# A change to a kernel

A Trainium2 kernel in raw Bass. Each change is traced through the code before it is run; then its result is given, and at the end why.

## The inputs

From the reference program:

~~~python
D_MODEL = 1024
BATCH = 1
SEQ = 256
DEPTH = 2
N_HEADS = 16
QK_NOPE_DIM = 64
QK_ROPE_DIM = 32
QK_DIM = QK_NOPE_DIM + QK_ROPE_DIM
V_HEAD_DIM = 64
Q_LORA_RANK = 384
KV_LORA_RANK = 256
ROPE_THETA = 10000.0
Q_BLOCK = 128
HYENA_WIDTH = 1024
HYENA_ORDER = 2
SHORT_CONV_WIDTH = 3
FILTER_EMB_DIM = 33
FILTER_HIDDEN = 64
DECAY_TARGET = 1e-2
FAST_DECAY_PCT = 0.3
SLOW_DECAY_PCT = 1.5
N_EXPERTS = 16
EC_CAPACITY_FACTOR = 2
EXPERT_FF = 1408
N_BRANCHES = 2
RMS_EPS = 1e-6
COL_Q = 0
COL_KV = COL_Q + Q_LORA_RANK
COL_KROPE = COL_KV + KV_LORA_RANK
COL_HYENA = COL_KROPE + QK_ROPE_DIM
COL_GATE = COL_HYENA + (HYENA_ORDER + 1) * HYENA_WIDTH
IN_COLS = COL_GATE + N_BRANCHES * D_MODEL
kernel_name = "hybrid_mla_hyena_ec_moe_encoder"
~~~

The reference program's inputs, by name, type and shape:

~~~text
x: float32 [1, 256, 1024]
norm1_w: float32 [2, 1024]
w_in: float32 [2, 1024, 5792]
q_a_norm_w: float32 [2, 384]
w_q_b: float32 [2, 384, 1536]
kv_a_norm_w: float32 [2, 256]
w_kv_b: float32 [2, 256, 2048]
q_norm_w: float32 [2, 96]
k_norm_w: float32 [2, 96]
short_conv_w: float32 [2, 3, 3072]
short_conv_b: float32 [2, 3072]
filt_w1: float32 [2, 33, 64]
filt_b1: float32 [2, 64]
filt_freq1: float32 [2, 64]
filt_w2: float32 [2, 64, 64]
filt_b2: float32 [2, 64]
filt_freq2: float32 [2, 64]
filt_w3: float32 [2, 64, 2048]
filt_skip: float32 [2, 2, 1024]
w_attn_branch: float32 [2, 1024, 1024]
w_hyena_branch: float32 [2, 1024, 1024]
w_out: float32 [2, 1024, 1024]
norm2_w: float32 [2, 1024]
router_w: float32 [2, 1024, 16]
expert_w_gate: float32 [2, 16, 1024, 1408]
expert_w_up: float32 [2, 16, 1024, 1408]
expert_w_down: float32 [2, 16, 1408, 1024]
~~~

## The kernel

This version passes the check below. Parts that the changes do not touch are left out, as marked.

~~~python
from contextlib import ExitStack
import concourse.bass as bass
from concourse import mybir
F32 = mybir.dt.float32
ALU = mybir.AluOpType
ACT = mybir.ActivationFunctionType
AX = mybir.AxisListType
ds = bass.ds
P = 128
D, S, DEPTH = 1024, 256, 2
SB, DB = S // P, D // P
NH, NOPE, ROPE, VD = 16, 64, 32, 64
QK = NOPE + ROPE
# ... lines 14 to 18 left out
CAP = 2 * S // E
GROUP = P // CAP
NG = E // GROUP
CT = P // CAP
FB = 3
FT = FB * P
# ... lines 25 to 29 left out
HW = 512
QC = 256
# ... lines 32 to 49 left out
SCR = NF_TILES * D + A_COLS - REGION
# ... lines 51 to 63 left out
C_ID = 0
# ... lines 65 to 82 left out
V_CW = V_KVA + KVB
# ... lines 84 to 87 left out
W_N2, W_RT = 0, DB
EP = 32
W_N = DB + DB * EP
def build(nc, x, vecs, fvecs, qkw_in, consts_in, decay_in, w_lat, w_q_b, units_in,
          filt12, filt3, filt3_next, w_ga, w_gbu, w_down, w_down_last, out):
    with ExitStack() as ctx:
# ... lines 94 to 102 left out
        xt = sb("x", SB * D)
        xnT_t = sb("xnT", DB * S)
# ... lines 105 to 108 left out
        fvec = sb("fvec", W_N)
        qkw = sb("qkw", 2 * QK)
        small = sb("small", 344)
        ps_t = ctx.enter_context(nc.psum_tensor("ps", [P, 8, 512], F32))
        def bank(b, n=512, off=0, rows=P, row0=0):
            return ps_t[row0:row0 + rows, b, off:off + n]
        ident = cst[:, C_ID:C_ID + P]
        x3 = xt[:, :].rearrange("p (b d) -> p b d", b=SB)
        xnT = xnT_t[:, :].rearrange("p (i s) -> p i s", i=DB)
        xn2 = xnT_t[:, :].rearrange("p (b d) -> p b d", b=SB)
        uT = uT_t[:, :].rearrange("p (c s) -> p c s", s=S)
        aT = aT_t[:, :].rearrange("p (i s) -> p i s", s=S)
# ... lines 121 to 123 left out
        k0 = SB * NH * QK
        k4 = R[:, k0:2 * k0].rearrange("p (b h c) -> p b h c", b=SB, h=NH)
        v_t = R[:, 2 * k0:2 * k0 + SB * D].rearrange("p (b c) -> p b c", b=SB)
# ... lines 127 to 129 left out
        h1T = (R[0:64, 10688:10688 + S], xnT_t[0:64, 960:960 + S])
        rr = (R[0:64, 10944:10944 + 768], xnT_t[0:64, 192:960])
        habs = (R[:, 10688:11712], xnT_t[:, 1024:2048])
# ... lines 133 to 142 left out
        hflt = ([W[:, i * 1024:(i + 1) * 1024].rearrange("p (b c) -> p b c", b=SB) for i in range(2)],
                [spec[1][:, 1, 0:SB, HW:D], xnT_t[:, 0:1024].rearrange("p (b c) -> p b c", b=SB)])
# ... lines 145 to 151 left out
        mT = uT_t[:, 2048:4096].rearrange("p (i s) -> p i s", s=S)
# ... lines 153 to 158 left out
        pick = uT_t[:, SCR + 2560 + FT:SCR + 2816 + FT].rearrange("p (b c) -> p b c", b=SB)
# ... lines 160 to 167 left out
        n1 = small[:, 0:4]
        lr = small[:, 4:12]
        r2 = small[:, 340:344]
        ssqk = small[:, 12:76]
        rqk = small[:, 76:140]
        kr = small[:, 140:204].rearrange("p (b t c) -> p b t c", b=SB, t=2)
        krA = small[:, 204:268].rearrange("p (b t c) -> p b t c", b=SB, t=2)
        kss = small[:, 268:270]
        nmax = small[:, 270:274]
        rsum = small[:, 274:278]
# ... lines 178 to 183 stand in the diff
        qsq_rows = uT_t[:, 3072:6144].rearrange("p (r c) -> p r c", c=QK)
        ksq_rows = aT_t[:, :].rearrange("p (r c) -> p r c", c=NOPE)
        pos_flat = late[:, FT + 48:FT + 48 + SB * E]
        sg = [ring[:, M1AT + i * 512:M1AT + (i + 1) * 512] for i in range(3)]
# ... lines 188 to 197 left out
        def unit8(L, n):
            return unit(L, n).rearrange("p (i c) -> p i c", i=DB)
        def second_home(L, e):
            return e % 2 == 1 or (L < DEPTH - 1 and e == E - 2)
        wg_a = (ring[:, GBU:2 * SLOT], region[:, NF_TILES * D:NF_TILES * D + A_COLS])
# ... lines 203 to 205 left out
        wd = R[:, 0:NF_TILES * D].rearrange("p (r d) -> p r d", r=NF_TILES)
        wd_last = R[:, 0:NF_TILES * D].rearrange("p (c r d) -> p c r d", c=D // QC, r=NF_TILES)
        names = """one_dve half_dve consts_in dft_in vec_in fvec_in qkw_in filt_in decay_in wqb_in filt3_in wgbu_in wga_third_in wga_last_in wu_tail_in out_done
        norm1_rms r_dve r2_dve xT_psum xw_dve xw_act r_psum xnT_dve lat_psum lat_rms lat_ready latT_psum latT_dve latT_act
        filt_psum arg_dve sin_act q_psum q_act kv_psum kv_dve ksq_act qkss_dve qkrms_act qw_pool kw_pool rqk_dve qkr_pool qkw_scaled qk_ready
        proj_psum conv_act conv_dve
        qkT_psum qkT_act score_psum max_dve exp_act p_dve pT_psum pT_dve pv_psum oT_act
# ... lines 213 to 219 stand in the diff
        s = {n: sem(n) for n in names}
        x_in = [sem(f"x_in{t}") for t in range(SB)]
        wlat_in = [sem(f"wlat_in{k}") for k in range(2)]
        wd_in = [sem(f"wd_in{b}") for b in range(5)]
# ... lines 224 to 227 left out
        def _(sp):
            for L in range(DEPTH):
                def unit_is_used(n):
                    if n == 0:
                        sp.wait_ge(s["kv_psum"], (L + 1) * 8)
                    elif n < 7:
                        sp.wait_ge(s["proj_psum"], L * 24 + 4 * n)
                    elif n < 11:
                        sp.wait_ge(s["gate_psum"], L * 8 + (4 if n < 9 else 8))
# ... lines 237 to 243 stand in the diff
                else:
                    sp.wait_ge(s["h_dve"], (L + 1) * 4)
                sp.wait_ge(s["up_done"], L * E + FREE)
                for k in range(2):
# ... lines 248 to 260 left out
                sp.wait_ge(s["xs_dve"], L * NG * 4 + FREE)
                sp.dma_start(fvec[:, :], fvecs[L]).then_inc(s["fvec_in"], 16)
# ... lines 263 to 273 left out
                def load_gate_a_second(c0, c1):
                    cols = slice(c0 - NF_TILES * D, c1 - NF_TILES * D)
# ... lines 276 to 283 left out
                def load_down(e):
                    sp.dma_start(R[:, 0:NF_TILES * D], w_down[L * E + e]).then_inc(wd_in[0], 16)
                def load_down_block(e, b, arrived):
                    cols = slice(CT * D * b, CT * D * b + len(TILES[b]) * D)
# ... lines 288 to 322 left out
                load_gate_a_second(NF_TILES * D, 12 * 1024)
                load_gate_a_second(REGION + 2048, REGION + SCR)
                sp.wait_ge(s["lgT_psum"], (L + 1) * SB)
                load_gate_a_second(12 * 1024 + SPARE, REGION - 3072)
                sp.wait_ge(s["xn2_act"], (L + 1) * SB)
# ... lines 328 to 358 left out
            for k, cols in enumerate((slice(0, 2 * QC), slice(2 * QC, 3 * QC), slice(3 * QC, D))):
                sp.wait_ge(s["x_dve"], DEPTH * E * 4 + X_FREE - 2 + k)
                sp.dma_start(out[0, :, cols].rearrange("(b p) d -> p b d", p=P), x3[:, :, cols]).then_inc(s["out_done"], 16)
            sp.wait_ge(s["out_done"], 48)
        @block.gpsimd
        def _(pool):
            def sum_of_halves(L):
                for it in range(4):
                    pool.wait_ge(s["habs_act"], L * 4 + it + 1)
                    nc.gpsimd.tensor_tensor(habs[L][:, 0:HW], habs[L][:, 0:HW], habs[L][:, HW:2 * HW],
                                            ALU.add).then_inc(s["habs_pool"], 1)
            for L in range(DEPTH):
# ... lines 371 to 382 left out
                pool.drain()
# ... lines 384 to 396 left out
        def _(pe):
            mm = nc.tensor.matmul
            tp = nc.tensor.transpose
# ... lines 400 to 406 left out
            def filter_hidden(L, k):
# ... lines 408 to 412 left out
                else:
                    pe.wait_ge(s["consts_in"], 16)
                    pe.wait_ge(s["sin_act"], 2 * L + 1)
                    mm(bank(7, S), w12[L][:, 64:64 + P], h1T[L], start=True, stop=True).then_inc(s["filt_psum"], 1)
# ... lines 417 to 473 left out
            for L in range(DEPTH):
# ... lines 475 to 622 left out
                def z_transposed(it):
# ... lines 624 to 631 left out
                    for par in range(2):
                        for j in range(4):
                            m = tp(bank(par, P, j * P), uT[:, 4 * c + j, par::2], ident)
                    m.then_inc(s["zT_psum"], 1)
                def to_spectrum(it):
# ... lines 637 to 643 left out
                    for f in range(2):
                        for par in range(2):
                            m = mm(bank(2 * f + par, rows=NK), basis(par, f), z_t[:, c, par], start=True, stop=True)
                        m.then_inc(s["zf_psum"], 1)
                def from_spectrum(it):
# ... lines 649 to 651 left out
                    for j in range(4):
                        for par in range(2):
                            for f in range(2):
                                a = C_IF + (2 * par + f) * P
                                m = mm(bank(5 + j // 2, P, (j % 2) * S + par * P), yf[:, 2 * par + f, j * P:(j + 1) * P],
# ... lines 657 to 659 left out
                def branch(i, g):
# ... lines 661 to 670 left out
                    for k in range(DB):
                        m = mm(bank(2 * (i % 2) + 1, S, g * S), unit8(L, n)[:, k, j * P:(j + 1) * P],
                               (uT if g else aT)[:, k], start=k == 0, stop=k == DB - 1)
# ... lines 674 to 727 left out
                def w_out(t, c, k0, k1):
                    if t == 0 and k0 == 0:
                        unit_arrived(L, 15 + c)
                    for k in range(k0, k1):
                        if t == 0 and c == 0 and k == DB - 1:
                            pe.wait_ge(s["merged_dve"], (L + 1) * 8)
                        m = mm(bank(4 + 2 * t + c), mT[:, k, t * P:(t + 1) * P], unit8(L, 15 + c)[:, k],
# ... lines 735 to 755 stand in the diff
                       start=True, stop=True).then_inc(s["lg_psum"], 1)
                pe.wait_ge(s["merged_dve"], L * 8 + 7)
                pe.wait_ge(s["consts_in"], 16)
                w_out(0, 0, 0, DB)
                w_out(0, 1, 0, DB)
# ... lines 761 to 778 stand in the diff
                    t, c = k // 2, k % 2
                    return mm(bank(4 + k), ident, x3[:, t, c * HW:(c + 1) * HW], start=True, stop=False)
                held(0)
                busy(3)
                pe.wait_ge(s["aff_dve"], (L + 1) * SB)
                for t in range(SB):
                    m = tp(bank(0, P, t * P, rows=E), aff[:, t], ident)
# ... lines 786 to 792 left out
                for t in range(SB):
                    m = tp(bank(1, E, t * E), work[:, t * P:(t + 1) * P], ident[0:E, 0:E])
                m.then_inc(s["leftT_psum"], 1)
                busy(1)
                pe.wait_ge(s["dft_in"], 16)
                pe.wait_ge(s["picked_dve"], L + 1)
                tri = cst[:, C_TRI:C_TRI + P]
                mm(bank(0, SB * E, S), tri, picked, start=True, stop=False)
                mm(bank(0, E, S + E), ones.to_broadcast([P, P]), picked[:, 0:E], start=False,
# ... lines 802 to 808 stand in the diff
                    def picked_rows(b):
                        if b >= 2:
# ... lines 811 to 816 stand in the diff
                    picked_rows(0)
                    picked_rows(1)
                    if g:
                        picked_rows(2)
                        picked_rows(3)
                    for q in range(GROUP):
                        e = g * GROUP + q
                        n = L * E + e
                        def product(b, w, i):
                            for j in range(CT):
# ... lines 827 to 829 left out
                                m = mm(bank(b, QW[j], rows=CAP, row0=CAP * j), xs[:, i, q * CAP:(q + 1) * CAP],
# ... lines 831 to 842 left out
                        if L == DEPTH - 1 and last and q == GROUP - 1:
                            pe.wait_ge(s["wga_last_in"], 16)
                        pe.wait_ge(s["sil_act"], n + FREE)
                        for i in range(DB):
# ... lines 847 to 849 left out
                            if q == 0 and i % 2 == 0:
                                pe.wait_ge(s["xs_dve"], 4 * (L * NG + g) + i // 2 + 1 + FREE)
# ... lines 852 to 860 left out
                        for i in range(1, DB):
                            if last and q == GROUP - 1 and i == UP_TAIL:
# ... lines 863 to 872 left out
                        for t in range(SB):
                            m = tp(bank(0 if e < HELD else 4, P, t * P), gsel[:, t], ident)
                        m.then_inc(s["gselT_psum"], 1)
                        pe.wait_ge(s["hid_dve"], n + 1 + FREE)
                        for b in range(FB):
                            r = CAP * len(TILES[b])
                            m = tp(bank(1 if e < HELD else 5, r, b * P), hid_e[0:r, b * P:(b + 1) * P], ident[0:r, 0:r])
                        m.then_inc(s["hT_psum"], 1)
                        if last and L < DEPTH - 1:
                            filter_ahead(L + 1, ahead[1], n)
                            if q < GROUP - 1:
# ... lines 884 to 888 left out
                        if last and q == GROUP - 1:
# ... lines 890 to 893 left out
                        for b in range(FB):
                            for c in range(2):
                                for j in range(len(TILES[b])):
                                    m = mm(bank(c, rows=CAP, row0=CAP * j),
# ... lines 898 to 911 left out
                def to_tokens(n, k, t, c):
                    if n - L * E < HELD:
                        mm(bank(4 + k), gselT[:, t * P:(t + 1) * P], o_sb[:, c * 512:(c + 1) * 512],
# ... lines 915 to 917 left out
                    mm(bank(6 + k % 2), gselT[:, t * P:(t + 1) * P], o_sb[:, c * 512:(c + 1) * 512],
                       start=True, stop=True).then_inc(s["y2_psum"], 1)
                def last_output(n):
                    def tiles(c, r0, r1):
                        for r in range(r0, r1):
                            b, j = r // CT, r % CT
                            m = mm(bank(5 - c % 2, QC, rows=CAP, row0=CAP * j), hT[:, b * P + CAP * j:b * P + CAP * (j + 1)],
# ... lines 925 to 967 left out
        def _(act):
            af = nc.scalar.activation
            def conv(L, b):
                ch = uT_block(b)
                act.wait_ge(s["proj_psum"], L * 24 + b + 1)
                af(uT[:, ch], bank(b % 2, S), ACT.Identity, bias=vec[:, V_CB + ch:V_CB + ch + 1],
                   scale=vec[:, V_CW + 24 + ch:V_CW + 25 + ch]).then_inc(s["conv_act"], 1)
# ... lines 975 to 982 left out
            for L in range(DEPTH):
# ... lines 984 to 1003 left out
                act.drain()
                af(n1[:, 2:4], n1[:, 0:2], ACT.Sqrt, bias=eps, scale=1.0 / D).then_inc(s["norm1_rms"], 1)
# ... lines 1006 to 1011 left out
                def hidden_sine(M, k):
                    act.wait_ge(s["arg_dve"], 2 * M + k + 1)
                    if k == 0:
                        m = af(h1T[M], rr[M][:, 2 * S:3 * S], ACT.Sin)
                    elif M > 0:
                        for n in range(2):
                            m = af(h2T[M][64 * n:64 * (n + 1)], rr[M][:, 2 * S:3 * S], ACT.Sin)
                    else:
                        for t in range(SB):
                            m = af(h2T[M][64 * t:64 * (t + 1)], rr[M][:, 2 * S + t * P:2 * S + (t + 1) * P], ACT.Sin)
                    m.then_inc(s["sin_act"], 1)
                def abs_h(M, it):
# ... lines 1024 to 1026 left out
                    af(habs[M].rearrange("p (b c) -> p b c", b=SB), hflt[M][it % 2], ACT.Abs).then_inc(s["habs_act"], 1)
                def odd_filter(M, it, banks):
                    n, c = it // 2, it % 2
                    for f in range(2):
                        act.wait_ge(s["dft_psum"], M * 8 + 2 * it + f + 1)
                        af(spec[M][0:NK, n, 2 + f, c * HW:(c + 1) * HW], bank(banks[f] + 1, rows=NK),
                           ACT.Copy).then_inc(s["hodd_act"], 1)
# ... lines 1034 to 1037 left out
                for t in range(SB):
                    af(uT_t[:, t * KSC:t * KSC + QR], bank(4 + 2 * t, QR), ACT.Square, accum_out=lr[:, t:t + 1])
                    af(uT_t[:, t * KSC + QR:t * KSC + QR + KVR], bank(5 + 2 * t, KVR), ACT.Square,
                       accum_out=lr[:, 2 + t:3 + t])
                act.wait_ge(s["r2_dve"], L + 1)
                act.drain()
                for k in range(4):
                    m = af(lr[:, 4 + k:5 + k], lr[:, k:k + 1], ACT.Sqrt, bias=eps, scale=r2[:, k:k + 1])
# ... lines 1046 to 1048 left out
                af(latT[:, 2], bank(3, S), ACT.Copy, scale=vec[:, V_QA + 2:V_QA + 3])
                af(latT[:, 3], bank(3, S, S), ACT.Copy, scale=vec[:, V_KVA:V_KVA + 1]).then_inc(s["latT_act"], 1)
# ... lines 1051 to 1054 left out
                for g in range(6):
                    t, c = g // 3, g % 3
                    act.wait_ge(s["q_psum"], L * 6 + g + 1)
                    af(qsq_flat[:, g * 512:(g + 1) * 512], bank((3 + g) % 7), ACT.Square)
                    af(q_t[:, t, c * 512:(c + 1) * 512], bank((3 + g) % 7), ACT.Copy).then_inc(s["q_act"], 1)
                    if L == 0 and g == 3:
                        hidden_sine(0, 1)
                for t in range(SB):
                    act.wait_ge(s["kv_dve"], L * 8 + 4 * t + 2)
                    af(ksq[:, t], k4[:, t, :, 0:NOPE], ACT.Square).then_inc(s["ksq_act"], 1)
# ... lines 1065 to 1067 left out
                af(rqk[:, :], ssqk[:, :], ACT.Sqrt, bias=eps, scale=1.0 / QK).then_inc(s["qkrms_act"], 1)
# ... lines 1069 to 1071 left out
                for h in range(NH + 1):
                    if h < NH:
                        act.wait_ge(s["qkT_psum"], L * NH + h + 1)
                        af(qkT[0:QK, h % 2], bank(2, rows=QK), ACT.Copy).then_inc(s["qkT_act"], 1)
                        act.wait_ge(s["max_dve"], L * NH + h + 1)
                        for t in range(SB):
                            c = 2 * (h % 2) + t
                            m = af(p_t[:, h % 2, t], bank(3 + h % 2, S, t * S), ACT.Exp, bias=nmax[:, c:c + 1],
                                   accum_out=rsum[:, c:c + 1])
                        m.then_inc(s["exp_act"], 1)
                        conv(L, next(blocks))
                    if h >= 1 and h % 2 == 0:
                        g = h - 1
                        act.wait_ge(s["pv_psum"], L * (NH // 2) + g // 2 + 1)
                        af(aT[:, g // 2], bank(7, S), ACT.Copy).then_inc(s["oT_act"], 1)
                def sigmoids(i, dst, b):
                    act.wait_ge(s["gate_psum"], L * 8 + i + 1)
                    af(dst, bank(b), ACT.Sigmoid).then_inc(s["sig_act"], 1)
                sigmoids(0, sg[0], 2)
                def z_out(it):
                    act.wait_ge(s["zT_psum"], L * 4 + it + 1)
                    for par in range(2):
                        m = af(z_t[:, it % 2, par], bank(par), ACT.Copy)
                    m.then_inc(s["z_act"], 1)
                def odd_z(it):
                    if it >= 1:
                        act.wait_ge(s["prod_dve"], L * 4 + it)
                    for f in range(2):
                        act.wait_ge(s["zf_psum"], L * 8 + 2 * it + f + 1)
                        af(ab[:, 2 + f], bank(2 * f + 1, rows=NK), ACT.Copy).then_inc(s["odd_act"], 1)
# ... lines 1102 to 1116 left out
                odd_z(2)
                sigmoids(4, sg[4], 7)
                z_out(3)
                sigmoids(5, sg[5], 7)
                odd_z(3)
# ... lines 1122 to 1131 stand in the diff
                def root(t):
                    af(n2[:, 2 + t:3 + t], n2b[:, t:t + 1], ACT.Sqrt, bias=n2[:, 2 + t:3 + t],
                       scale=1.0 / D).then_inc(s["norm2_rms"], 1)
                def scaled_copies(t, b):
                    act.wait_ge(s["xn2T_psum"], L * 8 + 4 * t + b + 1)
                    for i in (2 * b, 2 * b + 1):
                        m = af(aT[:, i, t * P:(t + 1) * P], bank(b, P, (i % 2) * S + t * P), ACT.Copy,
                               scale=fvec[:, W_N2 + i:W_N2 + i + 1])
                    m.then_inc(s["xn2T_act"], 1)
                def normed(t):
                    act.wait_ge(s["n2_dve"], L * SB + t + 1)
                    af(xn2[:, t], x3[:, t], ACT.Copy, scale=n2[:, t:t + 1]).then_inc(s["xn2_act"], 1)
                load_sqrt_table()
                squares(0, 0)
                act.wait_ge(s["fvec_in"], 16 * (L + 1))
                mean_of_first(0)
                squares(0, 1)
                root(0)
                scaled_copies(0, 1)
                scaled_copies(0, 3)
                normed(0)
# ... lines 1153 to 1161 stand in the diff
                       scale=n2[:, t:t + 1], accum_out=lmax[:, 2 + t:3 + t]).then_inc(s["lexp_act"], 1)
                normed(1)
                def filter_ahead(M, k):
                    if k < 2:
                        hidden_sine(M, k)
# ... lines 1167 to 1171 left out
                def expert(e, last, ahead=(), held=False):
# ... lines 1173 to 1175 left out
                    af(sil[:, 0:2 * P], bank(2, 2 * P), ACT.Silu)
                    af(sil[0:ROWS_LAST, 2 * P:FT], bank(2, P, 2 * P, rows=ROWS_LAST),
# ... lines 1178 to 1185 left out
                    af(gselT, bank(0 if held else 4, S), ACT.Copy).then_inc(s["gselT_act"], 1)
                    if ahead:
                        filter_ahead(L + 1, ahead[1])
                    if last:
                        act.wait_ge(s["o_quarter_psum"], L * 3 + 1)
                        af(o_sb[:, 0:QC], bank(5, QC), ACT.Copy).then_inc(s["o_first_act"], 1)
# ... lines 1192 to 1194 left out
                        af(o_sb[:, 3 * QC:D], bank(4, QC), ACT.Copy).then_inc(s["o_act"], 1)
                    else:
                        act.wait_ge(s["o_psum"], n + 1 + FREE)
                        af(o_sb[:, 0:512], bank(0), ACT.Copy).then_inc(s["o_act"], 1)
# ... lines 1199 to 1215 left out
        def _(dve):
            tt, ts, stt = nc.vector.tensor_tensor, nc.vector.tensor_scalar, nc.vector.scalar_tensor_tensor
            recip, copy, reduce = nc.vector.reciprocal, nc.vector.tensor_copy, nc.vector.tensor_reduce
            def conv(L, b):
# ... lines 1220 to 1222 left out
                stt(uT[:, ch, 1:S], bank(pb, S - 1), vec[:, V_CW + ch:V_CW + ch + 1], uT[:, ch, 1:S],
                    ALU.mult, ALU.add)
                dve.drain()
                stt(uT[:, ch, 0:S - 1], bank(pb, S - 1, 1), vec[:, V_CW + 48 + ch:V_CW + 49 + ch],
                    uT[:, ch, 0:S - 1], ALU.mult, ALU.add).then_inc(s["conv_dve"], 1)
            def sine_argument(L, k):
# ... lines 1229 to 1231 left out
                ts(a, bank(7, S, rows=64), vec[0:64, c:c + 1], vec[0:64, c + 1:c + 2], ALU.add, ALU.mult)
                dve.drain()
                ts(turns, a, 1.0 / TWO_PI, ROUND, ALU.mult, ALU.add)
                dve.drain()
                ts(turns, turns, ROUND, None, ALU.subtract)
                dve.drain()
                src = a
                for part in TWO_PI_PARTS:
                    stt(rest, turns, -part, src, ALU.mult, ALU.add)
                    dve.drain()
                    src = rest
                ts(rest, rest, PI_BELOW, -PI_BELOW, ALU.min, ALU.max).then_inc(s["arg_dve"], 1)
            def decayed(L, it):
# ... lines 1245 to 1251 left out
                for t in range(SB):
                    m = tt(hflt[L][c][:, t], bank(t), decay[L][:, t, c * HW:(c + 1) * HW], ALU.mult)
                m.then_inc(s["h_dve"], 1)
            def filter_parts(L, it, banks, sums):
                n, c = it // 2, it % 2
                cs = slice(c * HW, (c + 1) * HW)
                for f in range(2):
                    dve.wait_ge(s["hodd_act"], L * 8 + 2 * it + f + 1)
                    even, odd = bank(banks[f], rows=NK), spec[L][0:NK, n, 2 + f, cs]
                    tt(spec[L][0:NK, n, f, cs], even, odd, ALU.add)
                    tt(odd, even, odd, ALU.subtract).then_inc(s["spec_dve"], 1)
# ... lines 1263 to 1265 left out
                dve.drain()
                recip(hinv[:, k:k + 4], hsum[:, k:k + 4])
                tt(hskip[:, k:k + 4], hsum[:, k:k + 4], vec[:, V_SKIP + k:V_SKIP + k + 4], ALU.mult)
                dve.drain()
# ... lines 1270 to 1279 left out
            def rope(T, A, B, cos, sin, swap=None):
# ... lines 1281 to 1283 left out
                dve.drain()
                tt(T[:, :, 0], A[:, :, 0], B[:, :, 0], ALU.subtract)
                tt(T[:, :, 1], A[:, :, 1], B[:, :, 1], ALU.add)
            nc.vector.memset(small[:, 338:339], 1.0).then_inc(s["one_dve"], 1)
# ... lines 1288 to 1291 left out
            for L in range(DEPTH):
# ... lines 1293 to 1299 left out
                dve.drain()
# ... lines 1301 to 1309 left out
                dve.drain()
                lr_kt = lr[:, 0:4].rearrange("p (k t) -> p k t", t=SB)
                tt(lr_kt, lr_kt, n1[:, 0:2].unsqueeze(1).to_broadcast([P, 2, SB]), ALU.mult)
                dve.drain()
# ... lines 1314 to 1323 left out
                ts(latT[:, 4], bank(4, S), vec[:, V_KVA + 1:V_KVA + 2], None, ALU.mult).then_inc(s["latT_dve"], 1)
# ... lines 1325 to 1329 left out
                ts(qkw[:, 0:QK], qkw[:, 0:QK], QK ** -0.5, None, ALU.mult).then_inc(s["qkw_scaled"], 1)
# ... lines 1331 to 1336 left out
                dve.drain()
                reduce(kss, krA2, AX.X, ALU.add)
                dve.drain()
# ... lines 1340 to 1361 left out
                dve.drain()
# ... lines 1363 to 1368 left out
                dve.drain()
                for t in range(SB):
                    conv(L, 2 + 2 * t)
                    rk = rqk[:, 32 + 16 * t:48 + 16 * t]
                    if t == 0:
# ... lines 1374 to 1376 left out
                        tt(k4[:, 0, :, 0:NOPE], k4[:, 0, :, 0:NOPE], rk.unsqueeze(2).to_broadcast([P, NH, NOPE]),
                           ALU.mult)
                    conv(L, 3 + 2 * t)
                    tt(k4[:, t, :, NOPE:QK], kr2[:, t].unsqueeze(1).to_broadcast([P, NH, ROPE]),
# ... lines 1381 to 1386 left out
                    dve.drain()
# ... lines 1388 to 1391 left out
                for h in range(NH + 1):
                    g = h - 1
                    if h >= 1:
# ... lines 1395 to 1397 left out
                        dve.drain()
                        for t in range(SB):
                            m = ts(p_t[:, g % 2, t], p_t[:, g % 2, t], rsum[:, c + t:c + t + 1], None, ALU.mult)
# ... lines 1401 to 1419 left out
                def sums(it):
                    dve.drain()
                    for f in range(2):
                        dve.wait_ge(s["odd_act"], L * 8 + 2 * it + f + 1)
                        even, odd = bank(2 * f, rows=NK), ab[:, 2 + f]
                        tt(ab[:, f], even, odd, ALU.add)
                        tt(odd, even, odd, ALU.subtract).then_inc(s["b_dve"], 1)
                def products(it):
                    n, c = it // 2, it % 2
                    filt = spec[L][0:NK, n, :, c * HW:(c + 1) * HW]
                    by_part = [t.rearrange("p (k f) c -> p f k c", f=2) for t in (filt, ab, terms)]
                    filt_f, ab_f, terms_f = [[t[:, f] for f in range(2)] for t in by_part]
                    dve.drain()
                    tt(terms[:, :], ab[:, :], filt, ALU.mult)
                    dve.drain()
                    for f in range(2):
                        tt(ab_f[f], ab_f[f], filt_f[1 - f], ALU.mult)
                    dve.drain()
                    tt(terms_f[0], terms_f[0], terms_f[1], ALU.subtract)
                    dve.drain()
                    tt(terms_f[1], ab_f[0], ab_f[1], ALU.add).then_inc(s["prod_dve"], 1)
                def spectrum(it):
                    dve.drain()
                    if it >= 1:
                        dve.wait_ge(s["y_psum"], L * 8 + 2 * it)
                    for par, op in enumerate((ALU.add, ALU.subtract)):
                        m = tt(yf[:, 2 * par:2 * par + 2], terms[:, 0:2], terms[:, 2:4], op)
                    m.then_inc(s["yf_dve"], 1)
                def gate_z(it):
                    n, c = it // 2, it % 2
                    for jj in range(2):
                        dve.wait_ge(s["y_psum"], L * 8 + 2 * it + jj + 1)
                        b0 = 4 * c + 2 * jj
                        for r in range(2):
                            k = n * DB + b0 + r
                            in_time = uT[:, b0 + r].rearrange("p (m two) -> p m two", two=2)
                            stt(in_time, in_time, hskip[:, k:k + 1],
                                bank(5 + jj, S, r * S).rearrange("p (two m) -> p m two", two=2), ALU.mult, ALU.add)
                        dve.drain()
# ... lines 1459 to 1479 left out
                for i in range(DB):
                    dve.wait_ge(s["sig_act"], L * 8 + i + 1)
                    dve.wait_ge(s["branch_psum"], L * 8 + i + 1)
                    gm = gm_t[:, i % 2]
                    tt(gm, sg[i], bank(2 * (i % 2) + 1), ALU.mult)
                    dve.drain()
# ... lines 1486 to 1494 stand in the diff
                        m = ts(aT[:, i, t * P:(t + 1) * P], bank(b, P, (i % 2) * S + t * P),
                               fvec[:, W_N2 + i:W_N2 + i + 1], None, ALU.mult)
                    m.then_inc(s["xn2T_dve"], 1)
                def logits_by_k(t):
                    dve.wait_ge(s["lgT_psum"], L * SB + t + 1)
                    copy(lgT[:, t * P:(t + 1) * P], bank(4, P, t * P)).then_inc(s["lgT_dve"], 1)
                def inverse_norm(t):
                    dve.wait_ge(s["norm2_rms"], L * SB + t + 1)
                    recip(n2[:, t:t + 1], n2[:, 2 + t:3 + t]).then_inc(s["n2_dve"], 1)
                def largest(t):
                    dve.wait_ge(s["lg_psum"], L * SB + t + 1)
                    reduce(lmax[:, t:t + 1], bank(5 + t, E, t * E), AX.X, ALU.max, negate=True)
                    dve.drain()
                    tt(lmax[:, t:t + 1], lmax[:, t:t + 1], n2[:, t:t + 1], ALU.mult).then_inc(s["lmax_dve"], 1)
                def affinities(t):
                    dve.wait_ge(s["lexp_act"], L * SB + t + 1)
                    recip(lmax[:, 2 + t:3 + t], lmax[:, 2 + t:3 + t])
                    dve.drain()
                    ts(aff[:, t], aff[:, t], lmax[:, 2 + t:3 + t], None, ALU.mult).then_inc(s["aff_dve"], 1)
                dve.wait_ge(s["fvec_in"], 16 * (L + 1))
                x_mid(0)
                x_mid(1)
                x_mid(2)
                scaled_copies(0, 0)
                scaled_copies(0, 2)
# ... lines 1520 to 1528 stand in the diff
                affinities(0)
                affinities(1)
                dve.wait_ge(s["affT_psum"], L + 1)
                left = bank(0, S, rows=E)
                for _ in range(CAP // 8):
                    nc.vector.max(top8, left)
                    dve.drain()
                    m = nc.vector.match_replace(work, top8, left, -1.0)
                    dve.drain()
                    left = work
                m.then_inc(s["left_dve"], 1)
                dve.wait_ge(s["leftT_psum"], L + 1)
                ts(picked, bank(1, SB * E), 0.0, None, ALU.is_lt).then_inc(s["picked_dve"], 1)
                dve.wait_ge(s["rank_psum"], L + 1)
                dve.drain()
                tt(pos_flat, picked, bank(0, SB * E, S), ALU.mult)
# ... lines 1545 to 1555 stand in the diff
                               fvec[:, W_N2 + 2 * b:W_N2 + 2 * b + 2].unsqueeze(2).to_broadcast([P, 2, P]),
                               ALU.mult).then_inc(s["xs_dve"], 1)
                    for q in range(GROUP):
                        e = g * GROUP + q
                        n = L * E + e
                        for t in range(SB):
                            m = ts(gsel[:, t], cst[:, C_IOTA:C_IOTA + P], pos[:, t, ds(e, 1)],
                                   aff[:, t, ds(e, 1)], ALU.is_equal, ALU.mult)
# ... lines 1564 to 1568 left out
                        tt(hid_e[:, 0:2 * P], sil[:, 0:2 * P], bank(3, 2 * P), ALU.mult)
                        tt(hid_e[0:ROWS_LAST, 2 * P:FT], sil[0:ROWS_LAST, 2 * P:FT],
# ... lines 1571 to 1576 left out
                        if last and q == GROUP - 1:
# ... lines 1578 to 1581 left out
                        for k in range(4):
# ... lines 1583 to 1586 left out
                            xc = x3[:, t, c * 512:(c + 1) * 512]
                            if held:
                                copy(xc, bank(4 + k)).then_inc(s["x_dve"], HELD)
                            else:
                                tt(xc, xc, bank(6 + k % 2), ALU.add).then_inc(s["x_dve"], 1)
                def last_output(n):
                    def added(c):
                        dve.wait_ge(s["y2_psum"], n * 4 + c + 1)
                        xc = x3[:, :, c * QC:(c + 1) * QC]
                        tt(xc, xc, bank(6 + c % 2).rearrange("p (t c) -> p t c", t=SB), ALU.add).then_inc(s["x_dve"], 1)
# ... lines 1597 to 1604 left out
                with dve.Fori(1, NG - 1) as g:
                    group(g, False)
                group(NG - 1, True)
def constants():
# ... lines 1609 to 1640 left out
    delta = np.abs(np.linspace(low, high, D, dtype=f32))
    decay = np.exp(-tau[:, None] * delta[None]).astype(f32)
    decay = np.ascontiguousarray(decay[half_order].reshape(SB, P, D).transpose(1, 0, 2))
    return c, decay
def kernel(**inputs):
# ... lines 1646 to 1656 left out
    small = np.zeros((DEPTH, P, 4), np.float32)
    for i, name in enumerate(("filt_b1", "filt_freq1", "filt_b2", "filt_freq2")):
        small[:, 0:64, i] = a[name]
    vecs = np.concatenate([cols(a["norm1_w"]), cols(a["q_a_norm_w"]), cols(a["kv_a_norm_w"]),
                           cols(a["short_conv_w"].reshape(DEPTH, -1)), cols(a["short_conv_b"]),
                           cols(a["filt_skip"].reshape(DEPTH, -1)), small], 2)
# ... lines 1663 to 1706 left out
~~~

## The check

Each version is built for the chip and then run in the instruction-level simulator with its race detector on. The run must end, and the outputs must be finite and agree with the reference within bounds. A version can fail by a data race, a semaphore race, a deadlock, NaN or inf, wrong values, a read of memory that it has not written, or a refusal by the build. The simulator fills memory that was never written with NaN and refuses most reads of bytes that still belong to an earlier tile.

## Change 1, to the kernel above

~~~diff
--- before.py
+++ after.py
@@ -178,6 +178,7 @@
         n2 = small[:, 278:282]
         lmax = small[:, 282:286]
         kt = small[:, 286:288]
+        n2c = small[:, 286:287]
         n2b = small[:, 336:338]
         hsum, hinv, hskip = small[:, 288:304], small[:, 304:320], small[:, 320:336]
         krB = uT_t[:, 2600:2664].rearrange("p (b t c) -> p b t c", b=SB, t=2)
@@ -213,7 +214,7 @@
         f3_psum h_dve habs_act habs_pool dft_psum hsum_psum hodd_act spec_dve
         zT_psum z_act zf_psum odd_act b_dve prod_dve yf_dve y_psum post_dve
         gate_psum branch_psum sig_act merged_dve
-        wout_psum xmid_dve n2_dve norm2_rms xn2_act xn2T_psum xn2T_dve xn2T_act lgT_psum lgT_dve lg_psum lmax_dve lexp_act
+        wout_psum xmid_dve n2_dve norm2_rms xn2_act xn2T_psum xn2T_dve xn2T_act xn2T_last_dve lgT_psum lgT_dve lg_psum lmax_dve lexp_act
         aff_dve affT_psum left_dve leftT_psum picked_dve rank_psum x_held_psum wu_x_in
         pick_dve xs_psum xs_dve gsel_dve gselT_psum gselT_act gate_rows gate_a gate_done up_done sil_act hid_dve hT_psum hT_dve
         o_quarter_psum o_psum o_act o_first_act o_dve o_second_dve y2_psum x_dve""".split()
@@ -237,7 +238,7 @@
                     elif n < 15:
                         sp.wait_ge(s["branch_psum"], L * 8 + (4 if n < 13 else 8))
                     else:
-                        sp.wait_ge(s["wout_psum"], L * 4 + (3 if n == 15 else 4))
+                        sp.wait_ge(s["wout_psum"], L * 5 + (3 if n == 15 else 5))
                 if L == 0:
                     for t in range(SB):
                         sp.dma_start(x3[:, t], x[0, t * P:(t + 1) * P]).then_inc(x_in[t], 16)
@@ -735,21 +736,37 @@
                                start=k == 0, stop=k == DB - 1)
                     if k1 == DB:
                         m.then_inc(s["wout_psum"], 1)
+                def w_out_last(h, k0, k1):
+                    for k in range(k0, k1):
+                        m = mm(bank(7 - h, S), mT[:, k, P:2 * P], unit8(L, 16)[:, k, h * S:(h + 1) * S],
+                               start=k == 0, stop=k == DB - 1)
+                    if k1 == DB:
+                        m.then_inc(s["wout_psum"], 1)
+                def last_transposed(h):
+                    pe.wait_ge(s["xmid_dve"], L * 5 + 4 + h)
+                    for i in (4 + 2 * h, 5 + 2 * h):
+                        dst = bank(2, P) if i == 7 else bank(2 + h, P, i % 2 * S + P)
+                        m = tp(dst, x3[:, 1, i * P:(i + 1) * P], ident)
+                    m.then_inc(s["xn2T_psum"], 1)
                 def x_transposed(t, c):
-                    pe.wait_ge(s["xmid_dve"], L * 4 + 2 * t + c + 1)
+                    pe.wait_ge(s["xmid_dve"], L * 5 + 2 * t + c + 1)
                     for b in (2 * c, 2 * c + 1):
                         for i in (2 * b, 2 * b + 1):
                             m = tp(bank(b, P, i % 2 * S + t * P), x3[:, t, i * P:(i + 1) * P], ident)
                         m.then_inc(s["xn2T_psum"], 1)
-                def logits_by_k(t):
-                    for i in range(DB):
+                def logits_by_k(t, i0, i1):
+                    for i in range(i0, i1):
                         if i % 4 == 0:
                             pe.wait_ge(s["xn2T_dve"], 4 * L + 2 * t + 1 + i // 4)
+                        if i == 0 or (i == 4 and t == 0) or (i == 6 and t == 1):
                             pe.wait_ge(s["xn2T_act"], 4 * L + 2 * t + 1 + i // 4)
+                        if i == 7 and t == 1:
+                            pe.wait_ge(s["xn2T_last_dve"], L + 1)
                         m = mm(bank(4, P, t * P, rows=EP, row0=EP * (i % 4)),
                                fvec[:, W_RT + i * EP:W_RT + (i + 1) * EP], aT[:, i, t * P:(t + 1) * P],
                                start=i < 4, stop=i >= 4)
-                    m.then_inc(s["lgT_psum"], 1)
+                    if i1 == DB:
+                        m.then_inc(s["lgT_psum"], 1)
                 def logits(t):
                     pe.wait_ge(s["lgT_dve"], 2 * L + t + 1)
                     mm(bank(5 + t, E, t * E), lgT[:, t * P:(t + 1) * P], cst[:, C_SUM:C_SUM + E],
@@ -761,18 +778,22 @@
                 w_out(1, 0, 0, DB)
                 x_transposed(0, 0)
                 x_transposed(0, 1)
-                w_out(1, 1, 0, 3)
+                w_out_last(0, 0, 4)
                 pe.wait_ge(s["fvec_in"], 16 * (L + 1))
-                logits_by_k(0)
+                logits_by_k(0, 0, DB)
                 x_transposed(1, 0)
-                w_out(1, 1, 3, 6)
+                w_out_last(0, 4, DB)
                 logits(0)
-                w_out(1, 1, 6, DB)
-                x_transposed(1, 1)
+                w_out_last(1, 0, 4)
+                last_transposed(0)
+                w_out_last(1, 4, 6)
+                logits_by_k(1, 0, 6)
+                w_out_last(1, 6, DB)
+                last_transposed(1)
                 def busy(count):
                     for _ in range(count):
                         mm(bank(3, P), ident, ident, start=True, stop=True)
-                logits_by_k(1)
+                logits_by_k(1, 6, DB)
                 busy(1)
                 logits(1)
                 def held(k):
@@ -802,7 +823,6 @@
                    stop=True).then_inc(s["rank_psum"], 1)
                 busy(4)
                 def group(g, last):
-                    pe.wait_ge(s["pick_dve"], L * NG + g + 1)
                     pe.wait_ge(s["xn2_act"], (L + 1) * SB)
                     pe.wait_ge(s["o_act"], L * E + g * GROUP + FREE)
                     pe.wait_ge(s["o_dve"], L * E + g * GROUP + FREE)
@@ -811,6 +831,8 @@
                             pe.wait_ge(s["xs_dve"], 4 * (L * NG + g) + b - 1 + FREE)
                         for i in (2 * b, 2 * b + 1):
                             for t in range(SB):
+                                if i == 0:
+                                    pe.wait_ge(s["pick_dve"], 2 * (L * NG + g) + t + 1)
                                 m = mm(bank(b % 2, P, (i % 2) * P), xn2[:, t, i * P:(i + 1) * P], pick[:, t],
                                        start=t == 0, stop=t == SB - 1)
                         m.then_inc(s["xs_psum"], 1)
@@ -1122,10 +1144,21 @@
                 for i in range(6, DB):
                     sigmoids(i, sg[i], 7)
                 def squares(t, c):
-                    act.wait_ge(s["xmid_dve"], L * 4 + 2 * t + c + 1)
+                    act.wait_ge(s["xmid_dve"], L * 5 + 2 * t + c + 1)
                     af(xnT_t[:, D + c * HW:D + (c + 1) * HW], x3[:, t, c * HW:(c + 1) * HW], ACT.Square,
                        accum_out=(n2, n2b)[c][:, t:t + 1])
                     act.drain()
+                def last_squares(h):
+                    act.wait_ge(s["xmid_dve"], L * 5 + 4 + h)
+                    af(xnT_t[:, D + HW + h * S:D + HW + (h + 1) * S], x3[:, 1, HW + h * S:HW + (h + 1) * S], ACT.Square,
+                       accum_out=(n2c, n2b[:, 1:2])[h])
+                    act.drain()
+                def mean_of_third_quarter():
+                    af(n2[:, 3:4], n2c, ACT.Identity, bias=n2[:, 3:4], scale=1.0 / D)
+                    act.drain()
+                def last_copy():
+                    act.wait_ge(s["xn2T_psum"], L * 8 + 8)
+                    af(aT[:, 6, P:S], bank(3, P, P), ACT.Copy, scale=fvec[:, W_N2 + 6:W_N2 + 7]).then_inc(s["xn2T_act"], 1)
                 def mean_of_first(t):
                     af(n2[:, 2 + t:3 + t], n2[:, t:t + 1], ACT.Identity, bias=eps, scale=1.0 / D)
                     act.drain()
@@ -1153,9 +1186,11 @@
                 squares(1, 0)
                 mean_of_first(1)
                 scaled_copies(1, 1)
-                squares(1, 1)
+                last_squares(0)
+                mean_of_third_quarter()
+                last_copy()
+                last_squares(1)
                 root(1)
-                scaled_copies(1, 3)
                 for t in range(SB):
                     act.wait_ge(s["lmax_dve"], L * SB + t + 1)
                     af(aff[:, t], bank(5 + t, E, t * E), ACT.Exp, bias=lmax[:, t:t + 1],
@@ -1486,9 +1521,17 @@
                     tt(mT[:, i], gm[:, 0:S], gm[:, S:2 * S], ALU.add).then_inc(s["merged_dve"], 1)
                 def x_mid(k):
                     t, c = k // 2, k % 2
-                    dve.wait_ge(s["wout_psum"], L * 4 + k + 1)
+                    dve.wait_ge(s["wout_psum"], L * 5 + k + 1)
                     xc = x3[:, t, c * 512:(c + 1) * 512]
                     tt(xc, xc, bank(4 + k), ALU.add).then_inc(s["xmid_dve"], 1)
+                def x_mid_last(h):
+                    dve.wait_ge(s["wout_psum"], L * 5 + 4 + h)
+                    xc = x3[:, 1, HW + h * S:HW + (h + 1) * S]
+                    tt(xc, xc, bank(7 - h, S), ALU.add).then_inc(s["xmid_dve"], 1)
+                def last_copy():
+                    dve.wait_ge(s["xn2T_psum"], L * 8 + 8)
+                    ts(aT[:, 7, P:S], bank(2, P), fvec[:, W_N2 + 7:W_N2 + 8], None,
+                       ALU.mult).then_inc(s["xn2T_last_dve"], 1)
                 def scaled_copies(t, b):
                     dve.wait_ge(s["xn2T_psum"], L * 8 + 4 * t + b + 1)
                     for i in (2 * b, 2 * b + 1):
@@ -1520,9 +1563,11 @@
                 inverse_norm(0)
                 logits_by_k(0)
                 scaled_copies(1, 0)
+                x_mid_last(0)
+                scaled_copies(1, 2)
                 largest(0)
-                x_mid(3)
-                scaled_copies(1, 2)
+                x_mid_last(1)
+                last_copy()
                 inverse_norm(1)
                 logits_by_k(1)
                 largest(1)
@@ -1545,11 +1590,10 @@
                 dve.drain()
                 def group(g, last, first=False):
                     for t in range(SB):
-                        m = tt(pick[:, t].rearrange("p (q c) -> p q c", q=GROUP),
+                        tt(pick[:, t].rearrange("p (q c) -> p q c", q=GROUP),
                                cst[:, C_IOTA:C_IOTA + P].rearrange("p (q c) -> p q c", q=GROUP),
                                pos[:, t, ds(g * GROUP, GROUP)].unsqueeze(2).to_broadcast([P, GROUP, CAP]),
-                               ALU.is_equal)
-                    m.then_inc(s["pick_dve"], 1)
+                               ALU.is_equal).then_inc(s["pick_dve"], 1)
                     for b in range(4):
                         dve.wait_ge(s["xs_psum"], 4 * (L * NG + g) + b + 1)
                         tt(xs[:, 2 * b:2 * b + 2], bank(b % 2, S).rearrange("p (i c) -> p i c", i=2),
~~~

### Trace

1. The hunks in order.
- New name `n2c = small[:, 286:287]`, on the first column of `kt`.
- New semaphore `xn2T_last_dve`.
- SP: the `wout_psum` wait for units 15 and 16 becomes `L * 5 + 3` and `L * 5 + 5`.
- PE: `w_out_last(h)` writes 256 columns into bank 7-h. `last_transposed(h)` writes banks 2 and 3. The `xmid_dve` stride becomes 5. `logits_by_k` takes a range and new waits.
- PE order: `w_out(1, 1)` and `x_transposed(1, 1)` give way to the halves.
- PE group: the `pick_dve` wait moves inside `picked_rows`, one wait per t.
- ACT: `last_squares`, `mean_of_third_quarter` and `last_copy` replace `squares(1, 1)` and `scaled_copies(1, 3)`.
- DVE: `x_mid_last` and `last_copy` replace `x_mid(3)`; `pick_dve` is incremented per t.

2. Counts per layer.
- `wout_psum`: three `w_out` calls plus two halves give 5. SP's value 3 is `w_out(1, 0)`, the last reader of unit 15; value 5 is the last reader of unit 16.
- `xmid_dve`: 3 + 2 = 5.
- `xn2T_psum`: 2 + 2 + 2 + 1 + 1 = 8, and value 7 is `last_transposed(0)`, which `scaled_copies(1, 2)` waits for (4 + 2 + 1 = 7).
- `xn2T_dve` stays 4. `xn2T_act` is (0,1), (0,3), (1,1), `last_copy`, so 4.
- `pick_dve`: the wait `2 * (L * NG + g) + t + 1` gives 1, 2 at g = 0, and 7, 8 at g = 3; L = 1 ends at 16, which equals the increments.
- Waits on `xmid_dve`, `wout_psum` or `pick_dve` in left-out lines cannot be seen.

3. Can the new order deadlock? PE `w_out_last(0, 4, 8)` raises `wout_psum` to 4, and DVE `x_mid_last(0)` follows with `xmid_dve` 4. PE `logits(0)` needs `lgT_dve` 1, which DVE gave earlier. `last_transposed(0)` gives `xn2T_psum` 7, then `scaled_copies(1, 2)` gives `xn2T_dve` 4. `logits_by_k(1, 0, 6)` needs `xn2T_dve` 3 and 4 and `xn2T_act` 3; ACT's `scaled_copies(1, 1)` needs only `xn2T_psum` 6. `w_out_last(1, 6, 8)` gives 5, then `x_mid_last(1)`, `last_transposed(1)` with value 8, both `last_copy` calls, and `logits_by_k(1, 6, 8)`. ACT then runs `last_squares(1)` and `root(1)`, which DVE's `inverse_norm(1)` needs. Every wait has an earlier producer, so there is no cycle.

4. Bank 7, `w_out_last(0)`. The old `w_out(1, 1)` wrote `bank(4 + 2 + 1)` from the same place in the PE stream. The last ACT reader, `sigmoids(7, ..., 7)`, precedes `merged_dve` 8, which PE awaits in `w_out(0, 0)`. The accumulation is split around other matmuls in banks 4, 0, 1 and 5, none in bank 7. `held(3)` rewrites bank 7 only after PE has waited for `xmid_dve` 5.

5. Bank 6, `w_out_last(1)`. Is `x_mid(2)`'s read of bank 6 finished? `x_transposed(1, 0)` waits `xmid_dve` 3 earlier in the PE stream, which closes it. Between k = 0 and k = 7 PE touches banks 2 and 4 only. DVE's `largest(0)` reads `bank(5, E, 0)`, another bank. `x_mid_last(1)` reads bank 6 after `wout_psum` 5. `logits(1)` writes `bank(6, E, E)` after `last_transposed(1)` waited `xmid_dve` 5, so that read is done.

6. Bank 2, first half. `last_transposed(0)` writes columns 128:256 and 384:512. The earlier reader is DVE's `scaled_copies(0, 2)`, `xn2T_dve` 2, awaited at i = 4 of `logits_by_k(0)`. The later reader uses the same `(i % 2) * S + t * P` offsets.

7. Banks 3 and 2, second half. i = 6 lands in `bank(3, P, 128)`, matching ACT's `bank(3, P, P)`. The earlier reader `scaled_copies(0, 3)` is `xn2T_act` 2, awaited at i = 4, t = 0. i = 7 lands in bank 2 columns 0:128. Can that write meet `scaled_copies(1, 2)` still reading bank 2? The Trainium skill's page "PSUM — Partial Sum Buffer" states that disjoint columns of one bank and quadrant still collide, so order is needed. `logits_by_k(1, 0, 6)` at i = 4 waits `xn2T_dve` 2 + 1 + 1 = 4, which is that copy's increment, before `last_transposed(1)`. After value 8, ACT reads bank 3 and DVE reads bank 2, separate banks. `busy(1)` writes bank 3 after the i = 6 wait `xn2T_act` 2 + 1 + 6 // 4 = 4, which is ACT's `last_copy`.

8. Readers of `aT` for t = 1. Blocks 0,1 need `xn2T_dve` 3 (i = 0), blocks 2,3 need `xn2T_act` 3 (i = 0), blocks 4,5 `xn2T_dve` 4, block 6 `xn2T_act` 4, block 7 `xn2T_last_dve` L + 1. All are printed. For t = 0 the waits at i = 0 and i = 4 are as before. Earlier PE reads of `aT` in the branches precede the transposes, whose increment gates both copies; the same page states that matmuls complete in program order.

9. Bank 4 with the split group. i = 0..3 set `start` in four different quadrants, i = 4..7 accumulate. Between i = 5 and i = 6 only banks 6, 3 and 2 are written, so the bits survive. The t = 1 writes now start earlier: is DVE's `copy(lgT..., bank(4, P, 0))` finished? `logits(0)` waits `lgT_dve` 1 and still precedes them.

10. The norm. `squares(1, 0)` puts columns 0:512 in `n2[:, 1]`; `mean_of_first(1)` gives sum/D + eps in `n2[:, 3]`. `last_squares(0)` writes `n2c` for 512:768, with a drain, before its only read. `mean_of_third_quarter` adds `n2c`/D in place with output equal to the bias column, the form `root` has, then drains. `root(1)` adds `n2b[:, 1]`/D for 768:1024, written by `last_squares(1)` and drained. The total is right. The scratch `xnT_t[:, 1536:2048]` was last written by `squares(0, 1)`, with drains between; `normed(1)` writes it after `n2_dve`. Users of `kt` are left out; no other printed line of this phase touches column 286. `normed(1)` reads all of `x3[:, 1]` after ACT waited `xmid_dve` 5.

11. DVE neighbours. `x_mid_last(0)` and `x_mid_last(1)` write disjoint columns of `x3` that no adjacent DVE instruction reads. `inverse_norm(0)` and `largest(0)` are now further apart, and `largest` drains before reading `n2`. `last_copy` reads one PSUM tensor and an fp32 SBUF pointer scalar, which is legal.

12. The moved `pick_dve` wait. At i = 0 the t = 0 matmul waits for `pick[:, 0]` and the t = 1 matmul for `pick[:, 1]`; later i follow. The old wait also implied that DVE had passed its earlier reads of banks 0 and 1. Value 2n + 1 comes from a DVE instruction behind those same reads, after `dve.drain()` for g = 0, and it precedes the first bank write. For g ≥ 1 the PE loop that calls `group` is in left-out lines.

13. Weighing. No printed line gives a race, a cycle or a wrong sum. The riskiest new access is the transpose of block 7 into bank 2, closed by the wait on `xn2T_dve` 4 at i = 4. Unseen waits with old strides remain the open risk. The version is expected to pass.

Verdict before the run: it passes the check (chance of passing: 80 in 100).

### Result

The version passed the check. It also gave the right result on a Trainium2 chip.

## Why change 1 passed

A near version failed with a data race:

~~~text
PsumBankConflict: PSUM bank conflict (core 0): Activation READ(ps) and the earlier DVE READ(ps) both use PSUM bank 3, partitions 0-31, and nothing orders them: the earlier instruction is DVE instruction #351 and engine Activation is only synchronized with DVE instructions through #350.
[cut]
~~~

From that version to this one:

~~~diff
--- before.py
+++ after.py
@@ -746,5 +746,6 @@
                     pe.wait_ge(s["xmid_dve"], L * 5 + 4 + h)
                     for i in (4 + 2 * h, 5 + 2 * h):
-                        m = tp(bank(2 + h, P, i % 2 * S + P), x3[:, 1, i * P:(i + 1) * P], ident)
+                        dst = bank(2, P) if i == 7 else bank(2 + h, P, i % 2 * S + P)
+                        m = tp(dst, x3[:, 1, i * P:(i + 1) * P], ident)
                     m.then_inc(s["xn2T_psum"], 1)
                 def x_transposed(t, c):
@@ -1530,5 +1531,5 @@
                 def last_copy():
                     dve.wait_ge(s["xn2T_psum"], L * 8 + 8)
-                    ts(aT[:, 7, P:S], bank(3, P, S + P), fvec[:, W_N2 + 7:W_N2 + 8], None,
+                    ts(aT[:, 7, P:S], bank(2, P), fvec[:, W_N2 + 7:W_N2 + 8], None,
                        ALU.mult).then_inc(s["xn2T_last_dve"], 1)
                 def scaled_copies(t, b):
~~~

The easiest place to break was the new split of the last two transposed blocks: ACT's `last_copy` takes block 6 and DVE's `last_copy` takes block 7, both released by `xn2T_psum` reaching `L * 8 + 8`, with nothing between them. The Trainium skill's page "PSUM — Partial Sum Buffer" states that two engines on one bank and quadrant collide, reads against reads and disjoint columns included. The message agrees.

In the near version both blocks landed in bank 3: block 6 at columns 128:256, block 7 at `bank(3, P, S + P)`, columns 384:512. The message reports an Activation read and DVE read #351 of bank 3 with no order. The repair changes only where block 7 is written and where DVE's `last_copy` reads it, so these are the two copies.

The line `dst = bank(2, P) if i == 7 else ...` and the matching `bank(2, P)` in DVE's `last_copy` put the two readers in banks 3 and 2. The new write into bank 2 is ordered after DVE's `scaled_copies(1, 2)` by the wait `xn2T_dve` at `4 * L + 2 * t + 1 + i // 4`, value 4 at i = 4, t = 1, L = 0, which PE passes before `last_transposed(1)`. The other copies keep the engines apart by bank: DVE reads banks 0 and 2, ACT banks 1 and 3.

The trace in hindsight. Step 7 decided it: it applied the bank rule, closed the write of block 7 into bank 2 with `xn2T_dve` 4, and noted that after value 8 ACT reads bank 3 and DVE bank 2, the separation the near version lacked. One detail is false and harmless: step 4 lists bank 5 among the banks written inside the split of bank 7, but `logits(0)` comes after `w_out_last(0, 4, DB)`, so only banks 4, 0 and 1 are written between its two parts. Steps 2, 10 and 12 rested on left-out lines: waits with old strides, other users of `kt` column 286, and the PE loop that calls `group` with its `pick_dve` wait. The pass settles all three for this version.

To carry over. When the evacuation of transposed blocks is split between ScalarE and VectorE and one semaphore value releases both, with nothing else that orders the two, check that their sources lie in different PSUM banks or quadrants, since disjoint columns and read-only access do not help. Then check that the bank a block moves into has its earlier reader awaited by the PE.
